# A change to a kernel

A Trainium2 kernel in Tile for eight cores. Each change is traced through the code before it is run; then its result is given, and at the end why.

## The inputs

From the reference program:

~~~python
D_MODEL = 1024
BATCH = 1
SEQ = 512
DEPTH = 2
N_MIXERS = 2
EPS = 1e-6
LRU_WIDTH = 1280
LRU_BLOCKS = 10
LRU_BLOCK_W = LRU_WIDTH // LRU_BLOCKS
LRU_CONV = 4
LRU_C = 8.0
N_HEADS = 16
HEAD_DIM = 64
N_KV = 4
GROUP = N_HEADS // N_KV
N_BRANCH = 3
CMP_BLOCK = 32
CMP_STRIDE = 16
CMP_HIDDEN = 256
SEL_BLOCK = 64
N_SELECT = 8
WINDOW = 512
Q_BLOCK = 64
FORCED_BONUS = 1e4
NEG = -1e30
Q_COLS = N_HEADS * HEAD_DIM
KV_COLS = 2 * N_KV * HEAD_DIM
NSA_IN = Q_COLS + N_BRANCH * KV_COLS + N_BRANCH * N_HEADS
D_FF = 3072
FFN_CONV = 3
kernel_name = "hybrid_rglru_nsa_convffn"
~~~

## The kernel

This version passes the check below.

~~~python
from contextlib import ExitStack
import numpy as np
import ml_dtypes
import concourse.bass as bass
import concourse.tile as tile
from concourse import mybir
BF = mybir.dt.bfloat16
F32 = mybir.dt.float32
A = mybir.AluOpType
AF = mybir.ActivationFunctionType
X = mybir.AxisListType.X
GROUPS = [list(range(8))]
ALLC = ("core_a", "core_b", "hbm")
S = 512
N = 256
EPS = 1e-6
NEG = -1e30
bf16 = ml_dtypes.bfloat16
def input_shard_spec():
    return {
        "lru_w_out": (None, None, ALLC),
        "nsa_norm_g": (None, ALLC),
        "ffn_norm_g": (None, ALLC),
        "final_norm_g": (ALLC,),
        "nsa_w_out": (None, None, ALLC),
        "ffn_conv_w": (None, None, ALLC),
        "ffn_conv_b": (None, ALLC),
        "ffn_w_out": (None, None, ALLC),
    }
def _consts():
    ident = np.eye(128, dtype=np.float32)
    t = np.arange(128)
    tri = np.where(t[None, :] > t[:, None], NEG, 0.0)
    cm = np.zeros((128, 4, 32))
    for qt in range(4):
        tok = qt * 128 + t
        end = 16 * np.arange(32) + 31
        cm[:, qt, :] = np.where(end[None, :] <= tok[:, None], 0.0, NEG)
    cb = np.concatenate([tri, cm.reshape(128, 128)], axis=1).astype(bf16)
    pos = np.arange(S)
    hi, lo = 2 * (pos // 2), pos % 2
    one, zero = np.ones(S), np.zeros(S)
    kaug = np.concatenate([np.stack([one, zero, zero, hi, lo, hi, lo]),
                           np.stack([zero, one, zero, hi, lo, hi, lo])]).astype(bf16)
    b = np.arange(32)
    chi, clo, z32 = 16 * b, np.full(32, 15.5), np.zeros(32)
    caug = np.stack([z32, z32, z32 + 1, chi, clo, chi, clo]).astype(bf16)
    slopes = (2.0 ** (-8.0 * np.arange(1, 17) / 16)).astype(np.float32)
    shi = slopes.astype(bf16).astype(np.float32)
    slo = slopes - shi
    z = np.zeros(16)
    qa = np.stack([z, z, z, shi, shi, slo, slo], axis=1)
    qaug = np.repeat(qa[:, :, None], S, axis=2).astype(bf16)
    return ident.astype(bf16), cb, kaug, caug, np.ascontiguousarray(qaug.reshape(112, S))
def kernel(tc, ins, outs):
    E = mybir.EngineType
    with tc.manual_schedule(engines={E.PE, E.Activation, E.DVE, E.Pool, E.SP}):
        _body(tc, ins, outs)
def _body(tc, ins, outs):
    nc = tc.nc
    out = outs[0]
    pe, ve, sc, gp, sy = nc.tensor, nc.vector, nc.scalar, nc.gpsimd, nc.sync
    sc.preload_act_table_set("natural_log_exp_and_others")
    pidp = gp.partition_id()
    idn, cbn, kaugn, caugn, qaugn = _consts()
    id_d, cb_d = nc.inline_tensor(idn, name="idn"), nc.inline_tensor(cbn, name="cbn")
    ka_d, ca_d, qa_d = (nc.inline_tensor(kaugn, name="kan"), nc.inline_tensor(caugn, name="can"),
                        nc.inline_tensor(qaugn, name="qan"))
    es = ExitStack()
    W = es.enter_context(tc.sbuf_pool(name="W", bufs=1))
    R = es.enter_context(tc.sbuf_pool(name="R", bufs=1))
    wk = es.enter_context(tc.sbuf_pool(name="wk", bufs=2))
    ps = es.enter_context(tc.psum_pool(name="ps", bufs=1))
    def MM(shape=(128, N), dt=F32, tag="mm", name="mm"):
        return ps.tile(list(shape), dt, tag=tag, bufs=6 if tag == "mm" else 2, name=name)
    identt = W.tile([128, 128], BF, name="identt")
    cb = W.tile([128, 256], BF, name="cb")
    cf = W.tile([128, 257], F32, name="cf")
    ident = identt[:]
    tri, cmask = cb[:, 0:128], cb[:, 128:256].rearrange("p (q b) -> p q b", q=4)
    identf, onesf, valid = cf[:, 0:128], cf[:, 128:256], cf[:, 256:257]
    lwx = W.tile([128, 8, 256], BF, name="lwx")
    lwy = W.tile([128, 8, 256], BF, name="lwy")
    gw = W.tile([128, 2, 2, 128], BF, name="gw")
    lwo = W.tile([128, 10, 128], BF, name="lwo")
    fwi = [[W.tile([128, 8, 384], BF, name=f"fwi{h}") for h in range(2)], None]
    fwo = [W.tile([128, 8, 3, 128], BF, name="fwo"), None]
    wq = W.tile([128, 8, 128], BF, name="wq")
    wk12 = W.tile([128, 8, 2, 64], BF, name="wk12")
    wkv0 = W.tile([128, 8, 2, 64], BF, name="wkv0")
    wv12 = W.tile([128, 8, 134], BF, name="wv12")
    wg48 = W.tile([128, 8, 48], BF, name="wg48")
    nwo = W.tile([128, 8, 128], BF, name="nwo")
    w1 = [W.tile([128, 16, 256], BF, name=f"w1{kv}") for kv in range(2)]
    w2 = W.tile([128, 2, 2, 64], BF, name="w2")
    onesb = W.tile([128, 1], BF, name="onesb")
    mhalf = W.tile([128, 2], F32, name="mhalf")
    gcol = W.tile([128, 12], F32, name="gcol")
    fcw = W.tile([128, 2, 4, 3], BF, name="fcw")
    fcd = [W.tile([128, 3, 3, 128], BF, name=f"fcd{l}") for l in range(2)]
    fcwf = W.tile([128, 2, 4, 3], F32, name="fcwf")
    apad = W.tile([128, 3, 2 + S], BF, name="apad")
    ru = [[R.tile([128, 8, N], BF, name=f"ru{c}{b}") for b in range(2)] for c in range(2)]
    rh = [[R.tile([128, 8, N], BF, name=f"rh{s}{c}") for c in range(2)] for s in range(3)]
    rs = [[R.tile([128, 8, 2], F32, name=f"rs{s}{c}") for c in range(2)] for s in range(3)]
    rm = [[R.tile([128, 8, N], BF, name=f"rm{c}{i}") for i in range(3)] for c in range(2)]
    ro = [R.tile([128, 8, N], BF, name=f"ro{c}") for c in range(2)]
    x = ins["x"]
    L = es.enter_context(ExitStack())
    lp = L.enter_context(tc.sbuf_pool(name="lp", bufs=1))
    lx = lp
    xt = [lx.tile([128, 1024], BF, name=f"xt{t}") for t in range(4)]
    sy.dma_start(out=xt[0][:], in_=x[0, 0:128, :])
    sy.dma_start(out=identt[:], in_=id_d[:, :])
    sy.dma_start(out=xt[1][:], in_=x[0, 128:256, :])
    grow = lp.tile([12, 128], BF, name="grow")
    prow = lp.tile([8, 256], BF, name="prow")
    sy.dma_start(out=grow[0:8], in_=ins["lru_norm_g"][0].rearrange("(k c) -> k c", k=8))
    for t in (2, 3):
        sy.dma_start(out=xt[t][:], in_=x[0, t * 128:(t + 1) * 128, :])
    pid = sy.partition_id()
    b0 = (pid % 5) * 256
    lwi = ins["lru_w_in"]
    def load_lw(dst, off):
        for kk in range(2):
            sy.dma_start(out=dst[:, kk * 4:(kk + 1) * 4, :],
                         in_=lwi[0, kk * 512:(kk + 1) * 512, bass.ds(b0 + off, 256)].rearrange("(k p) c -> p k c", p=128))
    sy.dma_start(out=prow[4:5], in_=ins["lru_a_param"][0:1, bass.ds(b0, 256)])
    sy.dma_start(out=prow[0:4], in_=ins["lru_conv_w"][0, :, bass.ds(b0, 256)])
    sy.dma_start(out=prow[5:7], in_=ins["lru_gate_b"][0, :, bass.ds(b0, 256)])
    sy.dma_start(out=prow[7:8], in_=ins["lru_conv_b"][0:1, bass.ds(b0, 256)])
    load_lw(lwx, 1280)
    gp.dma_start(out=grow[8:10], in_=ins["ffn_norm_g"][:, :])
    gp.dma_start(out=grow[10:11], in_=ins["nsa_norm_g"][0:1])
    for g in range(2):
        sy.dma_start(out=gw[:, g], in_=ins["lru_gate_w"][0, g, bass.ds((pid % 5) * 2, 2)].rearrange("b c d -> c b d"))
    load_lw(lwy, 0)
    xo = lp.tile([128, 4, 128], BF, name="xo")
    sy.dma_start(out=xo[:], in_=x[0, :, bass.ds(pid * 128, 128)].rearrange("(t p) c -> p t c", p=128))
    sy.dma_start(out=lwo[:], in_=ins["lru_w_out"][0].rearrange("(b p) d -> p b d", p=128))
    def ffn_loads(l):
        res = []
        for kk in range(4):
            for h in range(2):
                dst = fwi[l][h][:, kk * 2:(kk + 1) * 2, :]
                res.append((dst, ins["ffn_w_in"][l, kk * 256:(kk + 1) * 256, bass.ds(pid * 384 + 3072 * h, 384)].rearrange(
                    "(k p) c -> p k c", p=128), dst[0:1, 0, 0:1]))
        for hh in range(4):
            dst = fwo[l][:, hh * 2:hh * 2 + 2]
            res.append((dst.rearrange("p r i d -> p r (i d)"),
                        ins["ffn_w_out"][l, hh * 768:(hh + 1) * 768].rearrange("(r p i) d -> p r (i d)", p=128, i=3),
                        dst[0:1, 0, 0, 0:1]))
        return res
    for dst, src, _ in ffn_loads(0):
        sy.dma_start(out=dst, in_=src)
    for l in range(2):
        sy.dma_start(out=fcw[:, l, 0:3, :], in_=ins["ffn_conv_w"][l].rearrange("k (p i) -> p k i", i=3))
        sy.dma_start(out=fcw[:, l, 3, :], in_=ins["ffn_conv_b"][l].rearrange("(p i) -> p i", i=3))
    sy.dma_start(out=cb[:], in_=cb_d[:, :])
    nwr = ins["nsa_w_in"][0].rearrange("(k p) c -> p k c", p=128)
    g64 = (pid // 2) * 64
    pend = []
    def later(dst, src, mark):
        pend.append((dst, src, mark))
    def load(n=1):
        for _ in range(n):
            if pend:
                dst, src, mark = pend.pop(0)
                gp.memset(mark, 0.0)
                sy.dma_start(out=dst, in_=src)
    for kk in range(2):
        later(wq[:, 4 * kk:4 * kk + 4], nwr[:, 4 * kk:4 * kk + 4, bass.ds(pid * 128, 128)], wq[0:1, 4 * kk, 0:1])
    later(wg48[:], nwr[:, :, 2560:2608], wg48[0:1, 0, 0:1])
    for br in (1, 2, 0):
        for kv in range(2):
            off = 1024 + 512 * br + 256 * kv
            dst = wkv0[:, :, kv, :] if br == 0 else (wk12[:, :, br - 1, :] if kv == 0 else
                                                    wv12[:, :, (br - 1) * 64:br * 64])
            later(dst, nwr[:, :, bass.ds(g64 + off, 64)], dst[0:1, 0, 0:1])
    for kv in range(2):
        later(w2[:, kv], ins["nsa_cmp_w2"][0, kv].rearrange("(t p) d -> p t d", p=128), w2[0:1, kv, 0, 0:1])
        for j in range(2):
            for ih in range(2):
                dst = w1[kv][64 * j:64 * j + 64, 8 * ih:8 * ih + 8]
                later(dst, ins["nsa_cmp_w1"][0, kv, 1024 * j + 512 * ih:1024 * j + 512 * ih + 512].rearrange(
                    "(i d) h -> d i h", d=64), dst[0:1, 0, 0:1])
    for r in range(2):
        dst = nwo[:, 4 * r:4 * r + 4]
        later(dst, ins["nsa_w_out"][0, 512 * r:512 * r + 512].rearrange("(k p) d -> p k d", p=128), dst[0:1, 0, 0:1])
    for _ in range(3):
        dst, src, _m = pend.pop(0)
        sy.dma_start(out=dst, in_=src)
    shared = [t[:] for s in ru for t in s] + [t[:] for s in rh for t in s] + [t[:] for s in rs for t in s] + \
             [t[:] for s in rm for t in s] + [t[:] for t in ro]
    state = {"i": 0}
    def ag(dst, src, pat="R p f -> S p R f"):
        cc = state["cc"]
        sem = cc.sems[state["i"]]
        state["i"] += 1
        inc = cc.remote_dma_broadcast_einops(dst, src, remote_sem=sem, repeat=pat)
        cc.wait_inc(sem, inc, acquire=[dst])
    warm = lp.tile([128, 512], BF, name="warm", tag="th")
    ve.memset(warm[:], 0.0)
    pw = MM([128, 512], name="pw")
    for _ in range(6):
        pe.matmul(pw[:], warm[:, 0:128], warm[:], start=True, stop=True)
    ve.memset(onesf, 1.0)
    ve.memset(valid, 1.0)
    ve.memset(valid[0:31], 0.0)
    ve.memset(mhalf[:], -0.5)
    ve.memset(onesb[:], 1.0 / 1024)
    xpad = lp.tile([128, 2, 3 + S], BF, name="xpad")
    ve.memset(xpad[:, :, 0:3], 0.0)
    ve.memset(apad[:, :, 0:2], 0.0)
    hs = lp.tile([128, 2, S], F32, name="hs")
    us = [W.tile([128, 2, N], BF, name=f"us{c}") for c in range(2)]
    xT = [lx.tile([128, 8, N], BF, name=f"xT{c}") for c in range(2)]
    gbh = lp.tile([128, 2, 2], F32, name="gbh")
    pcol = lp.tile([128, 2, 8], F32, name="pcol")
    sp = lp.tile([128, 2, 3], F32, name="sp")
    cdiag = lp.tile([128, 2, 4, 128], BF, name="cdiag")
    def gain_cols():
        pg = MM([128, 12], BF, tag="aux", name="pg")
        pe.transpose(pg[:, 0:8], grow[0:8, :], ident[0:8, 0:8])
        ve.tensor_copy(gcol[:, 0:8], pg[:, 0:8])
    def gain_cols2():
        pg = MM([128, 12], BF, tag="aux", name="pg")
        pe.transpose(pg[:, 0:11], grow[0:11, :], ident[0:11, 0:11])
        ve.tensor_copy(gcol[:, 8:11], pg[:, 8:11])
    def lru_cols():
        pp = MM([128, 2, 8], BF, tag="aux", name="pp")
        for b in range(2):
            pe.transpose(pp[:, b, :], prow[:, b * 128:(b + 1) * 128], ident[0:8, 0:8])
        ve.tensor_copy(pcol[:], pp[:])
        ap_ = pcol[:, :, 4]
        ve.scalar_tensor_tensor(sp[:, :, 0], ap_, -1.0, ap_, A.mult, A.max)
    def lru_cols2():
        ap_ = pcol[:, :, 4]
        sc.activation(sp[:, :, 1], sp[:, :, 0], AF.Exp, scale=-1.0)
        sc.activation(sp[:, :, 1], sp[:, :, 1], AF.Ln, bias=1.0)
        for k in range(4):
            gp.tensor_scalar(cdiag[:, 1, k, :], ident, pcol[:, 1, k:k + 1], None, A.mult)
        for k in range(4):
            ve.tensor_scalar(cdiag[:, 0, k, :], ident, pcol[:, 0, k:k + 1], None, A.mult)
    def lru_cols3():
        gp.tensor_scalar(gbh[:], pcol[:, :, 5:7], 0.5, None, A.mult)
        ap_ = pcol[:, :, 4]
        gp.tensor_scalar(sp[:, :, 2], ap_, -1.0, 0.0, A.mult, A.max)
        gp.tensor_tensor(sp[:, :, 2], sp[:, :, 2], sp[:, :, 1], A.add)
        gp.tensor_scalar(sp[:, :, 2], sp[:, :, 2], -4.0, None, A.mult)
    ssx = [lp.tile([128, 2], F32, name=f"ssx{c}") for c in range(2)]
    rcx = [lp.tile([128, 2], F32, name=f"rcx{c}") for c in range(2)]
    def x_tr(c):
        pts = [MM([128, 4, N], BF, name="ptx") for _ in range(2)]
        for t in range(2):
            for d in range(8):
                pe.transpose(pts[d // 4][:, d % 4, t * 128:(t + 1) * 128], xt[2 * c + t][:, d * 128:(d + 1) * 128], ident)
        return pts
    def x_ev(c, pts):
        for d in range(4):
            sc.activation(xT[c][:, d, :], pts[0][:, d, :], AF.Identity, scale=gcol[:, d:d + 1])
            ve.tensor_scalar(xT[c][:, 4 + d, :], pts[1][:, d, :], gcol[:, 4 + d:5 + d], None, A.mult)
    def junk(c):
        return av[c][:].bitcast(BF).rearrange("p b n -> p (b n)")
    def x_sq_act(c):
        sc.activation(junk(0), xt[2 * c][:], AF.Square, scale=1.0 / 32, accum_out=ssx[c][:, 0:1])
    def x_sq_ve(c):
        ve.scalar_tensor_tensor(junk(1), xt[2 * c + 1][:], 1.0 / 1024, xt[2 * c + 1][:], A.mult, A.mult,
                                accum_out=ssx[c][:, 1:2])
    def x_rs(c):
        gp.tensor_scalar(ssx[c][:], ssx[c][:], EPS, None, A.add)
        gp.tensor_tensor(rcx[c][:], ssx[c][:], mhalf[:], A.pow)
    def diag_bc(rc):
        dgs = []
        for t in range(2):
            dg = wk.tile([128, 128], F32, name="dg", bufs=4)
            ve.tensor_scalar(dg[:], identf, rc[:, t:t + 1], None, A.mult)
            dgs.append(dg)
        return dgs
    def mm_bc(dgs):
        pb = MM(tag="aux", name="pb")
        for t in range(2):
            pe.matmul(pb[:, t * 128:(t + 1) * 128], onesf, dgs[t][:], start=True, stop=True)
        rb = wk.tile([128, N], F32, name="rb")
        sc.activation(rb[:], pb[:], AF.Copy)
        return rb
    def post_h(pout, hprev, hnew, c, st, gi, sq_dve=False):
        o = c * N
        ve.tensor_tensor(hnew[:, o:o + N], pout[:], hprev[:, o:o + N], A.add)
        hg = wk.tile([128, N], BF, name="hg")
        ve.tensor_scalar(hg[:], hnew[:, o:o + N], gcol[:, gi:gi + 1], None, A.mult)
        ag(rh[st][c][:], hg[:])
        sq = wk.tile([128, N], BF, name="sq")
        if sq_dve:
            ve.tensor_tensor(sq[:], hnew[:, o:o + N], hnew[:, o:o + N], A.mult)
        else:
            sc.activation(sq[:], hnew[:, o:o + N], AF.Square)
        return sq
    def send_ss(sq, c, st):
        pss = MM([128, 2], tag="aux", name="pss")
        for t in range(2):
            pe.matmul(pss[:, t:t + 1], sq[:, t * 128:(t + 1) * 128], onesb[:], start=True, stop=True)
        sss = wk.tile([128, 2], F32, name="sss")
        ve.tensor_scalar(sss[:], pss[:], EPS / 8, None, A.add)
        ag(rs[st][c][:], sss[:])
    def rstd_col(st, c):
        s1 = wk.tile([128, 2], F32, name="s1")
        ve.tensor_reduce(s1[:], rs[st][c][:].rearrange("p r t -> p t r"), X, A.add)
        rc = wk.tile([128, 2], F32, name="rc")
        gp.tensor_tensor(rc[:], s1[:], mhalf[:], A.pow)
        return rc
    def two_chunks(outp, hprev, hnew, st, gi, steps):
        pa = MM(name="po")
        outp[0](pa, 0, outp[1])
        sqa = post_h(pa, hprev, hnew, 0, st, gi)
        load(2)
        pb_ = MM(name="po")
        outp[2](pb_, 0, outp[1] // 2)
        send_ss(sqa, 0, st)
        outp[2](pb_, outp[1] // 2, outp[1])
        sqb = post_h(pb_, hprev, hnew, 1, st, gi)
        load(2)
        rca = rstd_col(st, 0)
        dga = diag_bc(rca)
        steps(sqb, rca, dga)
    def lru_out(c):
        def f(p, lo, hi):
            order = [(r, b) for b in range(2) for r in range(5)]
            for n in range(lo, hi):
                r, b = order[n]
                pe.matmul(p[:], lwo[:, 2 * r + b, :], ru[c][b][:, r, :], start=(n == 0), stop=(n == 9))
        return f
    def ffn_out(l, c):
        def f(p, lo, hi):
            for n in range(lo, hi):
                i, r = n // 8, n % 8
                pe.matmul(p[:], fwo[l][:, r, i, :], rm[c][i][:, r, :], start=(n == 0), stop=(n == 23))
        return f
    def nsa_out(c):
        def f(p, lo, hi):
            for r in range(lo, hi):
                pe.matmul(p[:], nwo[:, r, :], ro[c][:, r, :], start=(r == 0), stop=(r == 7))
        return f
    def proj(w, c, b):
        p = MM(name="plx")
        for k in range(8):
            pe.matmul(p[:], w[:, k, b * 128:(b + 1) * 128], xT[c][:, k, :], start=(k == 0), stop=(k == 7))
        return p
    xc = [[lp.tile([128, N], BF, name=f"xc{c}{b}") for b in range(2)] for c in range(2)]
    tg = [lp.tile([128, 2, 2, N], F32, name=f"tg{c}") for c in range(2)]
    av = [lp.tile([128, 2, N], F32, name=f"LL{c}") for c in range(2)]
    vv = [lp.tile([128, 2, N], F32, name=f"vv{c}") for c in range(2)]
    bx = [lp.tile([128, 2, N], BF, name=f"bx{c}") for c in range(2)]
    yb = [None, None]
    def x_evac(c, pxs, rb):
        o = c * N
        for b in range(2):
            ve.tensor_tensor(xpad[:, b, 3 + o:3 + o + N], pxs[b][:], rb[:], A.mult)
    def conv_b(c, b):
        o = c * N
        pc = MM(name="pc")
        for k in range(4):
            pe.matmul(pc[:], cdiag[:, b, k, :], xpad[:, b, o + k:o + k + N], start=(k == 0), stop=(k == 3))
        if c == 0:
            sc.activation(xc[c][b][:], pc[:], AF.Identity, bias=pcol[:, b, 7:8])
        else:
            ve.tensor_scalar(xc[c][b][:], pc[:], pcol[:, b, 7:8], None, A.add)
    LLt = av
    pgs = {}
    def gate_mm(c, b):
        pgt = MM([128, 2, N], name="pgt")
        for g in range(2):
            pe.matmul(pgt[:, g, :], gw[:, g, b, :], xc[c][b][:], start=True, stop=True)
        pgs[c, b] = pgt
    def gate_r(c, b):
        sc.activation(tg[c][:, b, 0, :], pgs[c, b][:, 0, :], AF.Tanh, scale=0.5, bias=gbh[:, b, 0:1])
        ve.tensor_scalar(LLt[c][:, b], tg[c][:, b, 0, :], 1.0, sp[:, b, 2:3], A.add, A.mult)
    def gate_i(c, b):
        sc.activation(tg[c][:, b, 1, :], pgs[c, b][:, 1, :], AF.Tanh, scale=0.5, bias=gbh[:, b, 1:2])
    def gate_ev(c, b):
        gate_r(c, b)
        gate_i(c, b)
    ths = [lp.tile([128, 2, N], F32, name=f"th{c}") for c in range(2)]
    tiny = lp.tile([128, 1], F32, name="tiny")
    ve.memset(tiny[:], 1e-36)
    def gates2(c):
        sc.activation(ths[c][:], LLt[c][:], AF.Tanh, scale=-1.0)
        for b in range(2):
            gp.tensor_scalar(tg[c][:, b, 1, :], tg[c][:, b, 1, :], 0.5, 0.5, A.mult, A.add)
            gp.tensor_tensor(bx[c][:, b], tg[c][:, b, 1, :], xc[c][b][:], A.mult)
    def gates3(c):
        sc.activation(vv[c][:], LLt[c][:], AF.Exp, scale=2.0)
        sc.activation(av[c][:], LLt[c][:], AF.Exp)
        ve.scalar_tensor_tensor(vv[c][:], vv[c][:], 1.0, ths[c][:], A.add, A.mult)
    def gates4(c):
        sc.activation(vv[c][:], vv[c][:], AF.Ln, bias=tiny[:])
        sc.activation(vv[c][:], vv[c][:], AF.Exp, scale=0.5)
    def y_evac(c, pys, rb):
        yb[c] = lp.tile([128, 2, N], BF, name=f"yb{c}", tag=f"xt{c}")
        for b in range(2):
            ve.tensor_tensor(yb[c][:, b], pys[b][:], rb[:], A.mult)
    def warm_up(n):
        pw = MM([128, 512], tag="aux", name="pw")
        for _ in range(n):
            pe.matmul(pw[:], warm[:, 0:128], warm[:], start=True, stop=True)
    ve.tensor_copy(identf, ident)
    x_sq_act(0)
    pts = x_tr(0)
    x_sq_ve(0)
    x_sq_act(1)
    gain_cols()
    x_rs(0)
    ptsb = x_tr(1)
    x_ev(0, pts)
    lru_cols()
    dga = diag_bc(rcx[0])
    lru_cols2()
    x_ev(1, ptsb)
    warm_up(3)
    pxs = [proj(lwx, 0, 0)]
    rba = mm_bc(dga)
    lru_cols3()
    sc.activation(junk(0), xt[3][:], AF.Square, scale=1.0 / 32, accum_out=ssx[1][:, 1:2])
    sc.preload_act_table_set("gelu_apprx_tanh_and_others")
    pxs.append(proj(lwx, 0, 1))
    x_evac(0, pxs, rba)
    x_rs(1)
    pxb = [proj(lwx, 1, 0)]
    conv_b(0, 0)
    conv_b(0, 1)
    dgb = diag_bc(rcx[1])
    rbb = mm_bc(dgb)
    gate_mm(0, 0)
    gate_ev(0, 0)
    pxb.append(proj(lwx, 1, 1))
    gate_mm(0, 1)
    x_evac(1, pxb, rbb)
    gate_ev(0, 1)
    gates2(0)
    sc.preload_act_table_set("natural_log_exp_and_others")
    conv_b(1, 0)
    conv_b(1, 1)
    gate_mm(1, 0)
    gate_mm(1, 1)
    gates3(0)
    gates4(0)
    sc.preload_act_table_set("gelu_apprx_tanh_and_others")
    pys = [proj(lwy, 0, b) for b in range(2)]
    pys2 = [proj(lwy, 1, b) for b in range(2)]
    h = wk.tile([128, S], F32, name="h")
    ph = MM([128, 4, 128], BF, tag="aux", name="ph")
    for t in range(4):
        pe.transpose(ph[:, t, :], xo[:, t, :], ident)
    gys = []
    mus = vv
    def gelu_y(c):
        gy = lp.tile([128, 2, N], BF, name="gy", tag=f"xt{2 + c}")
        sc.activation(gy[:], yb[c][:], AF.Gelu_apprx_tanh)
        gys.append(gy)
    cc1 = es.enter_context(ExitStack())
    state["cc"] = cc1.enter_context(tc.collective(replica_groups=GROUPS, shared_outs=shared, sems=len(shared)))
    def scan(c, b):
        o = c * N
        ve.tensor_tensor_scan(hs[:, b, o:o + N], av[c][:, b], mus[c][:, b],
                              0.0 if c == 0 else hs[:, b, o - 1:o], A.mult, A.add)
    def u_send(c, b):
        o = c * N
        ve.tensor_tensor(us[c][:, b, :], hs[:, b, o:o + N], gys[c][:, b], A.mult)
        ag(ru[c][b][:], us[c][:, b, :])
    gp.tensor_copy(fcwf[:], fcw[:])
    y_evac(0, pys, rba)
    ve.tensor_tensor(mus[0][:], mus[0][:], bx[0][:], A.mult)
    scan(0, 0)
    scan(0, 1)
    gelu_y(0)
    u_send(0, 0)
    u_send(0, 1)
    load(2)
    warm_up(11)
    gate_r(1, 0)
    gate_r(1, 1)
    gate_i(1, 0)
    gate_i(1, 1)
    gates2(1)
    y_evac(1, pys2, rbb)
    for i in range(3):
        for k in range(3):
            ve.tensor_scalar(fcd[0][:, i, k, :], ident, fcwf[:, 0, k, i:i + 1], None, A.mult)
    gain_cols2()
    ve.tensor_copy(h[:].rearrange("p (t c) -> p t c", t=4), ph[:])
    h1 = wk.tile([128, S], F32, name="h")
    pa = MM(name="po")
    lru_out(0)(pa, 0, 10)
    sc.preload_act_table_set("natural_log_exp_and_others")
    gates3(1)
    sqa = post_h(pa, h, h1, 0, 0, 8, sq_dve=True)
    warm_up(4)
    send_ss(sqa, 0, 0)
    load(2)
    gates4(1)
    sc.preload_act_table_set("gelu_apprx_tanh_and_others")
    gelu_y(1)
    warm_up(5)
    ve.tensor_tensor(mus[1][:], mus[1][:], bx[1][:], A.mult)
    scan(1, 0)
    u_send(1, 0)
    scan(1, 1)
    u_send(1, 1)
    load(3)
    L.close()
    late = es.enter_context(tc.sbuf_pool(name="late", bufs=1))
    posr = late.tile([16, 2, 2, 64], BF, name="posr")
    b1r = late.tile([4, 128], BF, name="b1r")
    QT = [late.tile([71, S], BF, name=f"QT{h_}") for h_ in range(2)]
    KT = [late.tile([71, S], BF, name=f"KT{h_}") for h_ in range(2)]
    KC = late.tile([71, 32], BF, name="KC")
    C2 = [late.tile([128, 16 + S], BF, name=f"C2{kv}") for kv in range(2)]
    b1c = late.tile([128, 4], F32, name="b1c")
    V = late.tile([128, 4, 2, 65], BF, name="V")
    gts = late.tile([128, 4, 6], F32, name="gts")
    hbc = late.tile([128, 4, 1], F32, name="hbc")
    HID = late.tile([128, 4, 32], BF, name="HID")
    VC = [late.tile([32, 65], BF, name=f"VC{c}") for c in range(2)]
    osend = [late.tile([128, N], BF, name=f"osend{c}") for c in range(2)]
    gfb = late.tile([128, 128], BF, name="gfb")
    def late_smalls():
        for h_ in range(2):
            sy.dma_start(out=QT[h_][64:71, :], in_=qa_d[bass.ds(pid * 14 + 7 * h_, 7), :])
            sy.dma_start(out=KT[h_][64:71, :], in_=ka_d[7 * h_:7 * h_ + 7, :])
        sy.dma_start(out=KC[64:71, :], in_=ca_d[:, :])
        for kv in range(2):
            sy.dma_start(out=posr[:, kv], in_=ins["nsa_cmp_pos"][0, kv].rearrange("(j i) d -> i j d", j=2))
        sy.dma_start(out=b1r[:], in_=ins["nsa_cmp_b1"][0].rearrange("k (t c) -> (k t) c", c=128))
        sy.dma_start(out=gfb[:], in_=ins["final_norm_g"].rearrange("(o c) -> o c", o=1).to_broadcast([128, 128]))
    def ffn_stage(l, st, hooks, loads=((0, 0, 0), (0, 0, 0))):
        rb = [None, None]
        def H(c, n):
            for f in hooks.get((c, n), ()):
                r = f()
                if r is not None:
                    rb[c] = r
        for c in range(2):
            o = c * N
            src = rh[st][c]
            def mm(hf, i):
                p = MM(name="pf")
                for k in range(8):
                    pe.matmul(p[:], fwi[l][hf][:, k, i::3], src[:, k, :], start=(k == 0), stop=(k == 7))
                return p
            def ap(i, p):
                ve.tensor_tensor(apad[:, i, 2 + o:2 + o + N], p[:], rb[c][:], A.mult)
            def conv_g(i):
                pc = MM(name="pfc")
                for k in range(3):
                    pe.matmul(pc[:], fcd[l][:, i, k, :], apad[:, i, o + k:o + k + N], start=(k == 0), stop=(k == 2))
                gl = wk.tile([128, N], BF, name="gl", bufs=3)
                sc.activation(gl[:], pc[:], AF.Gelu_apprx_tanh, bias=fcwf[:, l, 3, i:i + 1])
                return gl
            def fin(i, p, gl):
                bb = wk.tile([128, N], BF, name="bb")
                ve.tensor_tensor(bb[:], p[:], rb[c][:], A.mult)
                m = wk.tile([128, N], BF, name="m", bufs=4)
                ve.tensor_tensor(m[:], gl[:], bb[:], A.mult)
                ag(rm[c][i][:], m[:])
                load(loads[c][i])
            a0 = mm(0, 0)
            H(c, 0)
            a1 = mm(0, 1)
            H(c, 1)
            ap(0, a0)
            b_0 = mm(1, 0)
            H(c, 2)
            ap(1, a1)
            g0 = conv_g(0)
            a2 = mm(0, 2)
            H(c, 3)
            g1 = conv_g(1)
            H(c, 3.5)
            fin(0, b_0, g0)
            b_1 = mm(1, 1)
            ap(2, a2)
            H(c, 4)
            g2 = conv_g(2)
            fin(1, b_1, g1)
            b_2 = mm(1, 2)
            H(c, 5)
            fin(2, b_2, g2)
    late_smalls()
    box = {}
    def lru_b(lo, hi):
        if lo == 0:
            box["p"] = MM(name="po")
        lru_out(1)(box["p"], lo, hi)
        if hi == 10:
            box["sq"] = post_h(box["p"], h, h1, 1, 0, 8)
    def rs0(c):
        box["dg", c] = diag_bc(rstd_col(0, c))
    ffn_stage(0, 0, {(0, 0): [lambda: rs0(0)], (0, 1): [lambda: mm_bc(box["dg", 0]), lambda: lru_b(0, 5)],
                     (0, 2): [lambda: lru_b(5, 10)], (0, 3.5): [lambda: send_ss(box["sq"], 1, 0)],
                     (1, 0): [lambda: rs0(1)], (1, 1): [lambda: mm_bc(box["dg", 1])]}, loads=((0, 2, 2), (0, 0, 0)))
    fwi[1] = [W.tile([128, 8, 384], BF, name=f"fwi{h_}") for h_ in range(2)]
    fwo[1] = W.tile([128, 8, 3, 128], BF, name="fwo")
    def cmp_prep():
        pb1 = MM([128, 36], BF, tag="aux", name="pb1")
        pe.transpose(pb1[:, 32:36], b1r[:], ident[0:4, 0:4])
        for kv in range(2):
            pe.transpose(pb1[:, kv * 16:kv * 16 + 16], posr[:, kv].rearrange("i j d -> i (j d)"), ident[0:16, 0:16])
        ve.tensor_copy(b1c[:], pb1[:, 32:36])
        for kv in range(2):
            ve.tensor_copy(C2[kv][:, 0:16], pb1[:, kv * 16:kv * 16 + 16])
        for br in range(3):
            gp.tensor_copy(wv12[:, :, 128 + 2 * br:130 + 2 * br], wg48[:, :, bass.ds(pidp * 2 + 16 * br, 2)])
        gp.memset(V[:, :, :, 64:65], 1.0)
        for c in range(2):
            gp.memset(VC[c][:, 64:65], 1.0)
    def p_q(c, rb):
        o = c * N
        pq = MM(name="pq")
        for k in range(8):
            pe.matmul(pq[:], wq[:, k, :], rh[1][c][:, k, :], start=(k == 0), stop=(k == 7))
        return pq
    def e_q(c, pq, rb):
        o = c * N
        for h_ in range(2):
            ve.scalar_tensor_tensor(QT[h_][0:64, o:o + N], pq[64 * h_:64 * h_ + 64, :], 0.125,
                                    rb[64 * h_:64 * h_ + 64, :], A.mult, A.mult)
    def p_k(c, w):
        pk = MM(name="pk")
        for k in range(8):
            pe.matmul(pk[:], w[:, k].rearrange("p b d -> p (b d)"), rh[1][c][:, k, :], start=(k == 0), stop=(k == 7))
        return pk
    def e_k(c, pk, rb):
        o = c * N
        for h_ in range(2):
            ve.tensor_tensor(KT[h_][0:64, o:o + N], pk[64 * h_:64 * h_ + 64, :], rb[64 * h_:64 * h_ + 64, :], A.mult)
    def e_kv0(c, p0, rb):
        o = c * N
        for kv in range(2):
            sl = slice(64 * kv, 64 * kv + 64)
            ve.tensor_tensor(C2[kv][0:64, 16 + o:16 + o + N], p0[sl, :], rb[sl, :], A.mult)
            lo = 16 if c == 0 else 0
            sc.activation(C2[kv][64:128, o + lo:o + N], C2[kv][0:64, o + lo + 16:o + N + 16], AF.Copy)
    def p_v(c, rc):
        for t in range(2):
            qt = 2 * c + t
            pv = MM([128, 134], name="pv")
            for k in range(8):
                pe.matmul(pv[:], rh[1][c][:, k, t * 128:(t + 1) * 128], wv12[:, k, :], start=(k == 0), stop=(k == 7))
            sc.activation(V[:, qt, :, 0:64], pv[:, 0:128].rearrange("p (b d) -> p b d", b=2), AF.Identity,
                          scale=rc[:, t:t + 1])
            sc.activation(gts[:, qt, :], pv[:, 128:134], AF.Identity, scale=rc[:, t:t + 1])
        g = gts[:, 2 * c:2 * c + 2, :]
        sc.activation(g, g, AF.Tanh, scale=0.5)
    def gate_fin(c):
        g = gts[:, 2 * c:2 * c + 2, :]
        ve.tensor_scalar(g, g, 0.5, 0.5, A.mult, A.add)
        if c == 0:
            ve.tensor_scalar(gts[:, 0, 0:2], gts[:, 0, 0:2], valid, None, A.mult)
    def cmp_mm(c):
        pc = MM([128, 4, 16], tag="aux", name="pcm")
        for kv in range(2):
            for t in range(2):
                for i in range(16):
                    pe.matmul(pc[:, kv * 2 + t, :], w1[kv][:, i, t * 128:(t + 1) * 128],
                              C2[kv][:, 256 * c + i:256 * c + i + 241:16], start=(i == 0), stop=(i == 15),
                              skip_group_check=True)
        return pc
    def cmp_act(c, pc):
        nn, nb0 = (15, 0) if c == 0 else (16, 15)
        if c == 0:
            ve.tensor_tensor(hbc[:, :, 0], pc[:, :, 0], b1c[:], A.add)
        z = wk.tile([128, 4, 16], F32, name="cz")
        z2 = wk.tile([128, 4, 16], F32, name="cz2")
        zz, y = z[:, :, 0:nn], z2[:, :, 0:nn]
        ve.tensor_tensor(zz, pc[:, :, 16 - nn:16], hbc[:].to_broadcast([128, 4, nn]), A.add)
        ve.tensor_tensor(y, zz, zz, A.mult)
        ve.tensor_scalar(y, y, 0.044715, 1.0, A.mult, A.add)
        ve.tensor_tensor(y, y, zz, A.mult)
        sc.activation(y, y, AF.Tanh, scale=0.7978845608028654)
        units["cmp", c] = y, zz
    def cmp_act2(c):
        nn, nb0 = (15, 0) if c == 0 else (16, 15)
        y, zz = units["cmp", c]
        ve.scalar_tensor_tensor(HID[:, :, nb0:nb0 + nn], y, 1.0, zz, A.add, A.mult)
    def cmp_fin(c):
        nn, nb0 = (15, 0) if c == 0 else (16, 15)
        pkc = MM([64, 32], tag="aux", name="pkc")
        for t in range(2):
            pe.matmul(pkc[:, 0:nn], w2[:, 0, t, :], HID[:, t, nb0:nb0 + nn], start=(t == 0), stop=(t == 1))
        ve.tensor_scalar(KC[0:64, nb0:nb0 + nn], pkc[:, 0:nn], 0.5, None, A.mult)
        nv = nb0 + nn
        pvc = MM([32, 64], tag="aux", name="pvc")
        for t in range(2):
            pe.matmul(pvc[0:nv], HID[:, 2 + t, 0:nv], w2[:, 1, t, :], start=(t == 0), stop=(t == 1))
        sc.activation(VC[c][0:nv, 0:64], pvc[0:nv, :], AF.Copy, scale=0.5)
    units = {}
    def busy(ap2, n=1):
        for _ in range(n):
            pe.matmul(ap2, ident, lwx[:].rearrange("p k c -> p (k c)")[:, 0:ap2.shape[1]], start=True, stop=True,
                      skip_group_check=True)
    def u_S(qt, h_):
        q0, Lk = qt * 128, qt * 128 + 128
        qa = QT[h_][:, q0:Lk]
        mn = late.tile([128, 3], BF, name="mn", bufs=4)
        if qt < 2:
            p = MM([128, 2, Lk], name="sn")
            tiles = [p[:, 0, :], p[:, 1, :]]
        else:
            tiles = [MM([128, Lk], name="sn")[:] for _ in range(2)]
        for br in range(2):
            pe.matmul(tiles[br], qa, KT[br][:, 0:Lk], start=True, stop=False, skip_group_check=True)
            pe.matmul(tiles[br][:, q0:Lk], ident, tri, start=False, stop=True, skip_group_check=True)
        if qt < 2:
            ve.tensor_reduce(mn[:, 0:2], p[:], X, A.max, negate=True)
        else:
            for br in range(2):
                ve.tensor_reduce(mn[:, br:br + 1], tiles[br], X, A.max, negate=True)
        units[qt, h_] = mn
    def u_Sc(qt, hs_=(0, 1)):
        q0, nb = qt * 128, 8 * qt + 7
        scm = MM([128, 2, 32], tag="aux", name="scm")
        for h_ in hs_:
            pe.matmul(scm[:, h_, 0:nb], QT[h_][:, q0:q0 + 128], KC[:, 0:nb], start=True, stop=False, skip_group_check=True)
            pe.matmul(scm[:, h_, 0:nb], ident, cmask[:, qt, 0:nb], start=False, stop=True, skip_group_check=True)
        for h_ in hs_:
            ve.tensor_reduce(units[qt, h_][:, 2:3], scm[:, h_, 0:nb], X, A.max, negate=True)
    def u_M(qt, h_):
        mn = units[qt, h_]
        pm = MM([3, 128], BF, tag="aux", name="pm")
        pe.transpose(pm[:], mn[:], ident)
        sc.activation(QT[h_][64:67, qt * 128:(qt + 1) * 128], pm[:], AF.Copy)
    def u_T(qt, h_):
        q0, Lk, nb = qt * 128, qt * 128 + 128, 8 * qt + 7
        qa = QT[h_][:, q0:Lk]
        pT = late.tile([128, 2, 4, 128], BF, name="pT", bufs=3)
        pC = late.tile([32, 128], BF, name="pC", bufs=3)
        if qt < 2:
            p = MM([128, 2, qt + 1, 128], name="st")
            busy(p[:].rearrange("p a b c -> p (a b c)"))
            tiles = [p[:, 0], p[:, 1]]
        else:
            tiles = [MM([128, qt + 1, 128], name="st")[:] for _ in range(2)]
            busy(tiles[0].rearrange("p a b -> p (a b)"))
        for br in range(2):
            for j in range(qt + 1):
                pe.matmul(tiles[br][:, j, :], KT[br][:, j * 128:(j + 1) * 128], qa, start=True, stop=(j < qt),
                          skip_group_check=True)
            pe.matmul(tiles[br][:, qt, :], tri, ident, start=False, stop=True, skip_group_check=True)
            if qt >= 2:
                sc.activation(pT[:, br, 0:qt + 1, :], tiles[br], AF.Exp)
        if qt < 2:
            sc.activation(pT[:, :, 0:qt + 1, :], p[:], AF.Exp)
        ptc = MM([32, 128], tag="aux", name="ptc")
        pe.matmul(ptc[0:nb, :], KC[:, 0:nb], qa, start=True, stop=False)
        pe.matmul(ptc[0:nb, :], cmask[:, qt, 0:nb], ident, start=False, stop=True)
        sc.activation(pC[0:nb, :], ptc[0:nb, :], AF.Exp)
        units[qt, h_] = (pT, pC)
    pos_ = {}
    def u_V(qt, h_):
        pT, pC = units[qt, h_]
        nb = 8 * qt + 7
        if h_ == 0:
            pos_[qt] = MM([128, 2, 3, 65], name="po4", tag="mm")
            busy(pos_[qt][:].rearrange("p a b c -> p (a b c)"))
        po = pos_[qt]
        pe.matmul(po[:, h_, 0, :], pC[0:nb, :], VC[qt // 2][0:nb, :], start=True, stop=True, skip_group_check=True)
        for br in range(2):
            for j in range(qt + 1):
                pe.matmul(po[:, h_, 1 + br, :], pT[:, br, j, :], V[:, j, br, :], start=(j == 0), stop=(j == qt),
                          skip_group_check=True)
    def u_comb(qt):
        po = pos_[qt]
        scl = late.tile([128, 2, 3, 1], F32, name="scl", bufs=2)
        ve.reciprocal(scl[:, :, :, 0], po[:, :, :, 64])
        ve.tensor_tensor(scl[:, :, :, 0], scl[:, :, :, 0], gts[:, qt, :].rearrange("p (b h) -> p h b", b=3), A.mult)
        tm = late.tile([128, 2, 3, 64], F32, name="tm", bufs=2)
        ve.tensor_tensor(tm[:], po[:, :, :, 0:64], scl[:].to_broadcast([128, 2, 3, 64]), A.mult)
        oc = late.tile([128, 2, 64], BF, name="oc", bufs=2)
        with nc.allow_low_precision(reason="a sum of three terms, rounded once to bf16"):
            ve.tensor_reduce(oc[:], tm[:].rearrange("p h b d -> p h d b"), X, A.add)
        units["o", qt] = oc
    def u_o(qt):
        pot = MM([128, 128], BF, tag="aux", name="pot")
        pe.transpose(pot[:], units["o", qt][:].rearrange("p h d -> p (h d)"), ident)
        sc.activation(osend[qt // 2][:, (qt % 2) * 128:(qt % 2) * 128 + 128], pot[:], AF.Copy)
    h3 = wk.tile([128, S], F32, name="h")
    nsa = {}
    def nsa_steps(sqb, rca, dga):
        sc.preload_act_table_set("exp_and_others")
        pq = p_q(0, None)
        send_ss(sqb, 1, 1)
        pend.extend(ffn_loads(1))
        load(2)
        p0 = p_k(0, wkv0)
        rba = mm_bc(dga)
        pk = p_k(0, wk12)
        for i in range(3):
            for k in range(3):
                ve.tensor_scalar(fcd[1][:, i, k, :], ident, fcwf[:, 1, k, i:i + 1], None, A.mult)
        e_kv0(0, p0, rba)
        e_q(0, pq, rba)
        p_v(0, rca)
        e_k(0, pk, rba)
        pc = cmp_mm(0)
        cmp_act(0, pc)
        nsa["rcb"] = rstd_col(1, 1)
        u_S(0, 0)
        u_S(0, 1)
        cmp_act2(0)
        dgb = diag_bc(nsa["rcb"])
        u_S(1, 0)
        pq = p_q(1, None)
        cmp_fin(0)
        u_S(1, 1)
        rbb = mm_bc(dgb)
        p0 = p_k(1, wkv0)
        u_Sc(0)
        u_Sc(1)
        e_q(1, pq, rbb)
        pk = p_k(1, wk12)
        for qt in range(2):
            for h_ in range(2):
                u_M(qt, h_)
        load(2)
        e_kv0(1, p0, rbb)
        u_T(0, 0)
        e_k(1, pk, rbb)
        gate_fin(0)
        u_T(0, 1)
        u_T(1, 0)
        u_S(2, 0)
        u_V(0, 0)
        u_V(0, 1)
        u_comb(0)
        u_T(1, 1)
        pc = cmp_mm(1)
        cmp_act(1, pc)
        u_V(1, 0)
        u_V(1, 1)
        u_comb(1)
        p_v(1, nsa["rcb"])
        u_o(0)
        cmp_act2(1)
        cmp_fin(1)
        u_S(2, 1)
        u_o(1)
        ag(ro[0][:], osend[0][:])
        load(2)
        u_Sc(2)
        u_M(2, 0)
        u_M(2, 1)
        u_S(3, 0)
        u_S(3, 1)
        gate_fin(1)
        u_Sc(3)
        u_T(2, 0)
        u_M(3, 0)
        u_M(3, 1)
        load(2)
        u_T(2, 1)
        u_V(2, 0)
        pa = MM(name="po")
        nsa_out(0)(pa, 0, 8)
        sqa = post_h(pa, h2, h3, 0, 2, 9)
        u_T(3, 0)
        u_V(2, 1)
        send_ss(sqa, 0, 2)
        u_comb(2)
        load(2)
        u_T(3, 1)
        u_V(3, 0)
        u_V(3, 1)
        u_comb(3)
        u_o(2)
    def tail_o():
        u_o(3)
        ag(ro[1][:], osend[1][:])
        nsa["dg"] = diag_bc(rstd_col(2, 0))
        sc.preload_act_table_set("gelu_apprx_tanh_and_others")
        load(99)
    h2 = wk.tile([128, S], F32, name="h")
    cmp_prep()
    two_chunks((ffn_out(0, 0), 24, ffn_out(0, 1)), h1, h2, 1, 10, nsa_steps)
    h3n = late.tile([128, 4, 128], F32, name="h3n")
    def second_collective():
        cc1.close()
        sh = [t[:] for s in rm for t in s] + [t[:] for s in ru for t in s] + [rs[2][1][:]]
        state["cc"] = es.enter_context(tc.collective(replica_groups=GROUPS, shared_outs=sh, sems=11))
        state["i"] = 0
    def out_b():
        p = MM(name="po")
        nsa_out(1)(p, 0, 8)
        nsa["sq"] = post_h(p, h2, h3, 1, 2, 9)
        second_collective()
    def ss_b():
        send_ss(nsa["sq"], 1, 2)
    def rs_b():
        nsa["dgb"] = diag_bc(rstd_col(2, 1))
    def h3_t(t):
        pn = MM([128, 128], tag="aux", name="pn")
        pe.transpose(pn[:], h3[:, t * 128:(t + 1) * 128], identf)
        sc.activation(h3n[:, t, :], pn[:], AF.Copy)
    ffn_stage(1, 2, {(0, 0): [tail_o], (0, 1): [lambda: mm_bc(nsa["dg"])], (0, 3): [out_b], (0, 3.5): [ss_b],
                     (0, 5): [lambda: h3_t(0), lambda: h3_t(1)], (1, 0): [rs_b], (1, 1): [lambda: mm_bc(nsa["dgb"])],
                     (1, 2): [lambda: h3_t(2), lambda: h3_t(3)]})
    def rfin(t):
        return ru[t // 2][t % 2]
    def fin_mm(t):
        c, o = t // 2, (t % 2) * 128
        po = MM([128, 128], name="pof")
        for n in range(24):
            i, r = n // 8, n % 8
            pe.matmul(po[:], rm[c][i][:, r, o:o + 128], fwo[1][:, r, i, :], start=(n == 0), stop=(n == 23))
        return po
    def fin_send(t, po):
        hf = late.tile([128, 128], F32, name="hf", bufs=2)
        ve.tensor_tensor(hf[:], po[:], h3n[:, t, :], A.add)
        sq = late.tile([128, 128], F32, name="sqf", bufs=2)
        sa = late.tile([128, 1], F32, name="sa", bufs=2)
        sc.activation(sq[:], hf[:], AF.Square, scale=1.0 / 32, accum_out=sa[:])
        msg = late.tile([128, 65], F32, name="msg", bufs=4)
        ve.tensor_tensor(msg[:].bitcast(BF)[:, 0:128], hf[:], gfb[:], A.mult)
        ve.tensor_scalar(msg[:, 64:65], sa[:], EPS / 8, None, A.add)
        ag(rfin(t)[:].bitcast(F32)[:, :, 0:65], msg[:])
    rcs = {}
    def recv_a(t):
        s1 = late.tile([128, 1], F32, name="s1f", bufs=2)
        ve.tensor_reduce(s1[:], rfin(t)[:].bitcast(F32)[:, :, 64], X, A.add)
        rcs[t] = late.tile([128, 1], F32, name="rcf", bufs=3)
        gp.tensor_tensor(rcs[t][:], s1[:], mhalf[:, 0:1], A.pow)
    def recv_b(t):
        ob = late.tile([128, 8, 128], BF, name="ob", bufs=3)
        if t == 3:
            ve.tensor_scalar(ob[:, 0:5], rfin(t)[:, 0:5, 0:128], rcs[t][:], None, A.mult)
            sc.activation(ob[:, 5:8], rfin(t)[:, 5:8, 0:128], AF.Identity, scale=rcs[t][:])
        else:
            ve.tensor_scalar(ob[:], rfin(t)[:, :, 0:128], rcs[t][:], None, A.mult)
        sy.dma_start(out=out[0, t * 128:(t + 1) * 128, :], in_=ob[:].rearrange("p r c -> p (r c)"))
    fin_send(0, fin_mm(0))
    fin_send(1, fin_mm(1))
    recv_a(0)
    fin_send(2, fin_mm(2))
    recv_b(0)
    recv_a(1)
    fin_send(3, fin_mm(3))
    recv_b(1)
    recv_a(2)
    recv_a(3)
    recv_b(2)
    recv_b(3)
    es.close()
~~~

## The check

Each version is built for the chip and then run in the instruction-level simulator with its race detector on. The run must end, and the outputs must be finite and agree with the reference within bounds. A version can fail by a data race, a semaphore race, a deadlock, NaN or inf, wrong values, a read of memory that it has not written, or a refusal by the build. The simulator fills memory that was never written with NaN and refuses most reads of bytes that still belong to an earlier tile. Tile gives a tile its slot at its first write; tiles of one tag take their slots in the order in which the code first writes them, while other ready work may be reordered; a deadlock over slots is found when the kernel is built.

## Change 1, to the kernel above

~~~diff
--- before.py
+++ after.py
@@ -125,11 +125,12 @@
         for kk in range(2):
             sy.dma_start(out=dst[:, kk * 4:(kk + 1) * 4, :],
                          in_=lwi[0, kk * 512:(kk + 1) * 512, bass.ds(b0 + off, 256)].rearrange("(k p) c -> p k c", p=128))
-    sy.dma_start(out=prow[4:5], in_=ins["lru_a_param"][0:1, bass.ds(b0, 256)])
-    sy.dma_start(out=prow[0:4], in_=ins["lru_conv_w"][0, :, bass.ds(b0, 256)])
-    sy.dma_start(out=prow[5:7], in_=ins["lru_gate_b"][0, :, bass.ds(b0, 256)])
-    sy.dma_start(out=prow[7:8], in_=ins["lru_conv_b"][0:1, bass.ds(b0, 256)])
     load_lw(lwx, 1280)
+    b0p = (pidp % 5) * 256
+    gp.dma_start(out=prow[4:5], in_=ins["lru_a_param"][0:1, bass.ds(b0p, 256)])
+    gp.dma_start(out=prow[0:4], in_=ins["lru_conv_w"][0, :, bass.ds(b0p, 256)])
+    gp.dma_start(out=prow[5:7], in_=ins["lru_gate_b"][0, :, bass.ds(b0p, 256)])
+    gp.dma_start(out=prow[7:8], in_=ins["lru_conv_b"][0:1, bass.ds(b0p, 256)])
     gp.dma_start(out=grow[8:10], in_=ins["ffn_norm_g"][:, :])
     gp.dma_start(out=grow[10:11], in_=ins["nsa_norm_g"][0:1])
     for g in range(2):
@@ -187,7 +188,7 @@
     for r in range(2):
         dst = nwo[:, 4 * r:4 * r + 4]
         later(dst, ins["nsa_w_out"][0, 512 * r:512 * r + 512].rearrange("(k p) d -> p k d", p=128), dst[0:1, 0, 0:1])
-    for _ in range(3):
+    for _ in range(2):
         dst, src, _m = pend.pop(0)
         sy.dma_start(out=dst, in_=src)
     shared = [t[:] for s in ru for t in s] + [t[:] for s in rh for t in s] + [t[:] for s in rs for t in s] + \
@@ -236,8 +237,6 @@
         ve.scalar_tensor_tensor(sp[:, :, 0], ap_, -1.0, ap_, A.mult, A.max)
     def lru_cols2():
         ap_ = pcol[:, :, 4]
-        sc.activation(sp[:, :, 1], sp[:, :, 0], AF.Exp, scale=-1.0)
-        sc.activation(sp[:, :, 1], sp[:, :, 1], AF.Ln, bias=1.0)
         for k in range(4):
             gp.tensor_scalar(cdiag[:, 1, k, :], ident, pcol[:, 1, k:k + 1], None, A.mult)
         for k in range(4):
@@ -250,16 +249,19 @@
         gp.tensor_scalar(sp[:, :, 2], sp[:, :, 2], -4.0, None, A.mult)
     ssx = [lp.tile([128, 2], F32, name=f"ssx{c}") for c in range(2)]
     rcx = [lp.tile([128, 2], F32, name=f"rcx{c}") for c in range(2)]
-    def x_tr(c):
+    def x_tr(c, mid=None):
         pts = [MM([128, 4, N], BF, name="ptx") for _ in range(2)]
         for t in range(2):
             for d in range(8):
                 pe.transpose(pts[d // 4][:, d % 4, t * 128:(t + 1) * 128], xt[2 * c + t][:, d * 128:(d + 1) * 128], ident)
+            if t == 0 and mid is not None:
+                mid()
         return pts
     def x_ev(c, pts):
-        for d in range(4):
+        for d in range(3):
             sc.activation(xT[c][:, d, :], pts[0][:, d, :], AF.Identity, scale=gcol[:, d:d + 1])
-            ve.tensor_scalar(xT[c][:, 4 + d, :], pts[1][:, d, :], gcol[:, 4 + d:5 + d], None, A.mult)
+        for d in (4, 5, 6, 7, 3):
+            ve.tensor_scalar(xT[c][:, d, :], pts[d // 4][:, d % 4, :], gcol[:, d:d + 1], None, A.mult)
     def junk(c):
         return av[c][:].bitcast(BF).rearrange("p b n -> p (b n)")
     def x_sq_act(c):
@@ -361,10 +363,7 @@
         pc = MM(name="pc")
         for k in range(4):
             pe.matmul(pc[:], cdiag[:, b, k, :], xpad[:, b, o + k:o + k + N], start=(k == 0), stop=(k == 3))
-        if c == 0:
-            sc.activation(xc[c][b][:], pc[:], AF.Identity, bias=pcol[:, b, 7:8])
-        else:
-            ve.tensor_scalar(xc[c][b][:], pc[:], pcol[:, b, 7:8], None, A.add)
+        ve.tensor_scalar(xc[c][b][:], pc[:], pcol[:, b, 7:8], None, A.add)
     LLt = av
     pgs = {}
     def gate_mm(c, b):
@@ -405,20 +404,21 @@
             pe.matmul(pw[:], warm[:, 0:128], warm[:], start=True, stop=True)
     ve.tensor_copy(identf, ident)
     x_sq_act(0)
-    pts = x_tr(0)
+    pts = x_tr(0, gain_cols)
     x_sq_ve(0)
-    x_sq_act(1)
-    gain_cols()
     x_rs(0)
     ptsb = x_tr(1)
     x_ev(0, pts)
+    x_sq_act(1)
     lru_cols()
     dga = diag_bc(rcx[0])
-    lru_cols2()
+    sc.activation(sp[:, :, 1], sp[:, :, 0], AF.Exp, scale=-1.0)
+    sc.activation(sp[:, :, 1], sp[:, :, 1], AF.Ln, bias=1.0)
     x_ev(1, ptsb)
-    warm_up(3)
+    warm_up(2)
     pxs = [proj(lwx, 0, 0)]
     rba = mm_bc(dga)
+    lru_cols2()
     lru_cols3()
     sc.activation(junk(0), xt[3][:], AF.Square, scale=1.0 / 32, accum_out=ssx[1][:, 1:2])
     sc.preload_act_table_set("gelu_apprx_tanh_and_others")
@@ -428,14 +428,14 @@
     pxb = [proj(lwx, 1, 0)]
     conv_b(0, 0)
     conv_b(0, 1)
-    dgb = diag_bc(rcx[1])
-    rbb = mm_bc(dgb)
     gate_mm(0, 0)
     gate_ev(0, 0)
+    dgb = diag_bc(rcx[1])
+    gate_mm(0, 1)
+    rbb = mm_bc(dgb)
+    gate_ev(0, 1)
     pxb.append(proj(lwx, 1, 1))
-    gate_mm(0, 1)
     x_evac(1, pxb, rbb)
-    gate_ev(0, 1)
     gates2(0)
     sc.preload_act_table_set("natural_log_exp_and_others")
     conv_b(1, 0)
@@ -504,6 +504,10 @@
     ve.tensor_tensor(mus[1][:], mus[1][:], bx[1][:], A.mult)
     scan(1, 0)
     u_send(1, 0)
+    box = {}
+    def rs0(c):
+        box["dg", c] = diag_bc(rstd_col(0, c))
+    rs0(0)
     scan(1, 1)
     u_send(1, 1)
     load(3)
@@ -576,28 +580,26 @@
             H(c, 3)
             g1 = conv_g(1)
             H(c, 3.5)
+            ap(2, a2)
             fin(0, b_0, g0)
             b_1 = mm(1, 1)
-            ap(2, a2)
             H(c, 4)
             g2 = conv_g(2)
             fin(1, b_1, g1)
             b_2 = mm(1, 2)
             H(c, 5)
+            H(c, 5.5)
             fin(2, b_2, g2)
     late_smalls()
-    box = {}
     def lru_b(lo, hi):
         if lo == 0:
             box["p"] = MM(name="po")
         lru_out(1)(box["p"], lo, hi)
         if hi == 10:
             box["sq"] = post_h(box["p"], h, h1, 1, 0, 8)
-    def rs0(c):
-        box["dg", c] = diag_bc(rstd_col(0, c))
-    ffn_stage(0, 0, {(0, 0): [lambda: rs0(0)], (0, 1): [lambda: mm_bc(box["dg", 0]), lambda: lru_b(0, 5)],
+    ffn_stage(0, 0, {(0, 0): [lambda: mm_bc(box["dg", 0])], (0, 1): [lambda: lru_b(0, 5)],
                      (0, 2): [lambda: lru_b(5, 10)], (0, 3.5): [lambda: send_ss(box["sq"], 1, 0)],
-                     (1, 0): [lambda: rs0(1)], (1, 1): [lambda: mm_bc(box["dg", 1])]}, loads=((0, 2, 2), (0, 0, 0)))
+                     (0, 5): [lambda: rs0(1)], (1, 0): [lambda: mm_bc(box["dg", 1])]}, loads=((0, 2, 2), (0, 0, 0)))
     fwi[1] = [W.tile([128, 8, 384], BF, name=f"fwi{h_}") for h_ in range(2)]
     fwo[1] = W.tile([128, 8, 3, 128], BF, name="fwo")
     def cmp_prep():
@@ -698,6 +700,9 @@
         for _ in range(n):
             pe.matmul(ap2, ident, lwx[:].rearrange("p k c -> p (k c)")[:, 0:ap2.shape[1]], start=True, stop=True,
                       skip_group_check=True)
+    def idle(n):
+        t = MM([128, 512], name="idle")
+        busy(t[:], n)
     def u_S(qt, h_):
         q0, Lk = qt * 128, qt * 128 + 128
         qa = QT[h_][:, q0:Lk]
@@ -841,12 +846,14 @@
         p_v(1, nsa["rcb"])
         u_o(0)
         cmp_act2(1)
+        idle(2)
         cmp_fin(1)
         u_S(2, 1)
         u_o(1)
         ag(ro[0][:], osend[0][:])
         load(2)
         u_Sc(2)
+        idle(2)
         u_M(2, 0)
         u_M(2, 1)
         u_S(3, 0)
@@ -857,6 +864,7 @@
         u_M(3, 0)
         u_M(3, 1)
         load(2)
+        idle(1)
         u_T(2, 1)
         u_V(2, 0)
         pa = MM(name="po")
@@ -870,14 +878,15 @@
         u_T(3, 1)
         u_V(3, 0)
         u_V(3, 1)
+        nsa["rc"] = rstd_col(2, 0)
         u_comb(3)
         u_o(2)
+        load(99)
     def tail_o():
         u_o(3)
         ag(ro[1][:], osend[1][:])
-        nsa["dg"] = diag_bc(rstd_col(2, 0))
+        nsa["dg"] = diag_bc(nsa["rc"])
         sc.preload_act_table_set("gelu_apprx_tanh_and_others")
-        load(99)
     h2 = wk.tile([128, S], F32, name="h")
     cmp_prep()
     two_chunks((ffn_out(0, 0), 24, ffn_out(0, 1)), h1, h2, 1, 10, nsa_steps)
@@ -900,8 +909,8 @@
         pn = MM([128, 128], tag="aux", name="pn")
         pe.transpose(pn[:], h3[:, t * 128:(t + 1) * 128], identf)
         sc.activation(h3n[:, t, :], pn[:], AF.Copy)
-    ffn_stage(1, 2, {(0, 0): [tail_o], (0, 1): [lambda: mm_bc(nsa["dg"])], (0, 3): [out_b], (0, 3.5): [ss_b],
-                     (0, 5): [lambda: h3_t(0), lambda: h3_t(1)], (1, 0): [rs_b], (1, 1): [lambda: mm_bc(nsa["dgb"])],
+    ffn_stage(1, 2, {(0, 0): [tail_o, lambda: mm_bc(nsa["dg"])], (0, 2): [out_b], (0, 3.5): [ss_b],
+                     (0, 5): [lambda: h3_t(0), lambda: h3_t(1)], (0, 5.5): [rs_b], (1, 0): [lambda: mm_bc(nsa["dgb"])],
                      (1, 2): [lambda: h3_t(2), lambda: h3_t(3)]})
     def rfin(t):
         return ru[t // 2][t % 2]
~~~

### Trace

1. The hunks in order:
 - The four `prow` loads move from `sy` to `gp`, with offset `b0p` from `pidp`, after `load_lw(lwx, 1280)`.
 - Two `pend` entries are issued at once instead of three.
 - `lru_cols2` loses its Exp/Ln pair, which becomes inline code.
 - `x_tr` takes a `mid` callback. `x_ev` gives plane 3 of `pts[0]` to `ve`.
 - `conv_b` always evacuates on `ve`.
 - Startup order changes: `gain_cols`, `x_sq_act(1)`, `lru_cols2`, `dgb`/`rbb`, `gate_mm(0, 1)`, and `warm_up(2)`.
 - `box`/`rs0` move up, and `rs0(0)` runs before `scan(1, 1)`.
 - In `ffn_stage`, `ap(2, a2)` moves before `fin(0, ...)` and a hook point 5.5 appears. Both hook tables change.
 - `idle(n)` is new, tag "mm", called three times.
 - `rstd_col(2, 0)` and `load(99)` move into `nsa_steps`. `out_b` moves from (0,3) to (0,2), and `rs_b` to (0,5.5).

2. `prow` loads. Does the offset belong to the issuing engine? `pidp = gp.partition_id()` is read at the top of `_body`, and `b0p = (pidp % 5) * 256` is used only in `gp.dma_start`. The largest offset is 1024, so the slice ends at 1280, the width. Rows 4, 0..3, 5..6 and 7 fill all eight rows. The reader is `pe.transpose(pp[:, b, :], prow[...])` in `lru_cols`, later in program order, so Tile gives it waits on those DMAs. No cast occurs if the source is bf16, and a cast on this queue is allowed anyway.

3. The `pend` count. Entries: wq 2, wg48 1, branches 6, then per kv one w2 and four w1 (10), nwo 2; total 21. With two popped, 19 remain: 0 wg48, 1–6 branches, 7 w2[0], 8–11 w1[0], 12 w2[1], 13–16 w1[1], 17–18 nwo. Does each load still precede its reader? Calls before `ffn_stage(0)` are 2+2+3 = 7, so entries 0–6 are written. `cmp_prep` reads `wg48` and adds columns 128.. to `wv12`; both are in. `ffn_stage(0)` adds 4 (7–10), `two_chunks` adds 2+2 (11–14), and the first `load(2)` in `nsa_steps` takes 15 and 16. `cmp_mm(0)`, the first reader of `w1`, comes after that. The next `load(2)`, after `u_M`, takes 17 and 18, well before `nsa_out(0)`. The shift by one leaves no reader ahead of its load.

4. `ffn_loads(1)`: twelve entries are appended after both `ffn_out` calls have been written. Three later `load(2)` calls take six, and the moved `load(99)` takes six, before `ffn_stage(1, ...)`. The slots of `fwi[1]` and `fwo[1]` belonged to layer 0, whose last readers are `ffn_stage(0)` and `ffn_out(0, 1)`, earlier in program order. The first writing memset can therefore get its slot.

5. Startup PSUM. Each `ptx` tile is 4·256·2 = 2048 bytes, one bank. One `pw` plus four `ptx` make five of six "mm" slots; `pxs[0]` takes a sixth or a freed one, and all four `ptx` have their evacuations written before it. `gain_cols` inside `x_tr(0)` uses "aux", so it never touches a `ptx` bank. `gcol[:, 0:8]` is written before `x_ev(0)`.

6. `x_ev`: do `sc` and `ve` now meet in one bank? `sc` reads planes 0–2 of `pts[0]` while `ve` reads plane 3 last, `pts[3 // 4][:, 3, :]`. The Trainium skill's PSUM page says that two engines in one bank and quadrant at once collide, reads against reads included. Both accesses go to the same tile, and Tile serializes same-bank accesses of two engines within a tensor, so `ve` follows `sc`. Planes 0..7 of `xT` are each written once: 0,1,2 by `sc`, 4,5,6,7,3 by `ve`.

7. Statistics. `x_rs(0)` needs both columns of `ssx[0]`: `x_sq_act(0)` and `x_sq_ve(0)` come before. `x_rs(1)` needs `x_sq_act(1)` and the inline Square of `xt[3]`; both still precede it. Exp reads `sp[:, :, 0]` from `lru_cols()`, Ln follows, and `lru_cols3` reads column 1 after that. Both functions run before the gelu table set is loaded. `cdiag` is built by `lru_cols2` before `conv_b(0, 0)`.

8. `conv_b` on `ve` with a PSUM input and a [128,1] scalar is a legal form, one PSUM tensor input, SBUF output. In the gate reorder `pxb[0]`, the `pc` tiles and two `pgt` are at most four live at once, since the `pc` tiles are evacuated directly. `rbb` exists before `x_evac(1, pxb, rbb)`. The two `rb` slots hold `rba` and `rbb` until the `y_evac` calls; the next `rb` comes in `ffn_stage(0)`.

9. `rs0(0)` early. `ve.tensor_reduce` waits for `rs[0][0]` from all cores. Can cores wait on each other? Every core issues `send_ss(sqa, 0, 0)` earlier in its program, and that send depends on `ru[0]` only, sent earlier still. `u_send(1, 1)`, which is held behind, is not needed for it. No cycle. `dg` has four slots and the first four tiles are dead by then.

10. Hook tables. Stage 0: (0,0) returns `rb` before `ap(0, a0)`. `rs0(1)` at (0,5) follows `send_ss(box["sq"], 1, 0)` at 3.5, and `mm_bc(box["dg", 1])` runs at (1,0). Stage 1: `tail_o` returns None and sets `nsa["dg"]` from `nsa["rc"]`, then `mm_bc` returns `rb`. `rs_b` at 5.5 follows `ss_b` at 3.5 and precedes (1,0). `ap(2, a2)` still precedes `conv_g(2)`.

11. `out_b` at (0,2): the live "mm" tiles are `a1`, `b_0` and `po`. `ag(ro[1], ...)` was issued in `tail_o`. The send of `rh[2][1]` is still in the first collective; then `second_collective()` resets the index. After it come rs[2][1], six `rm` and four `ru`: 11 sends, matching `sems=11`. `fin(0, ...)`, the first `rm` send, is still after the switch. `h3_t(0)` at (0,5) reads finished `h3`.

12. `idle`: [128,512] fp32 is one bank, and `busy` reads `lwx` viewed as 2048 columns, 0:512, loaded at the start. Could six slots be held at a call? At the first, `po4` for qt 0 and 1 is already combined and the `pv`, `sn` tiles evacuated. At the second and third, every earlier score tile has its reader written before. `po4` of qt 2 starts after the last `idle`. The tile is never read, so its own writes end its life.

13. `nsa["rc"]`: `rc` has two slots; it takes `rca`'s, last read by `p_v(0)`. `rs_b` takes that of `rcb`, last read by `p_v(1)`. `rs[2][0]` was sent after `u_V(2, 1)`, before the reduce, on every core.

14. Weighing: no step ended in a fault. The riskiest new access is the shared `pts[0]` read by `sc` and `ve`, closed by the per-tensor bank tracking on `pts[d // 4][:, d % 4, :]`. The next is the early wait in `rs0(0)`, closed by the earlier `send_ss(sqa, 0, 0)`. The internals of the collective close are not printed, which leaves some doubt. The forecast is that the version passes.

Verdict before the run: it passes the check (chance of passing: 88 in 100).

### Result

The version passed the check.

## Why change 1 passed

A near version read memory that it had not written, or went out of bounds:

~~~text
concourse.bass_interp.WorkerFailure: Worker process crashed during simulation: 3 (exit code 1), 4 (exit code 1), 5 (exit code 1), 6 (exit code 1), 8 (exit code 1)
Worker 3 raised RuntimeError: Attempt to read data for sbuf tensor fwi0_903 (id: 159) accessed memory that's potentially conflicting with
- fwi0_118 (line 86, id: 13)
(The other workers' errors are in this exception's `raised`, and on stderr.)
~~~

From that version to this one:

~~~diff
--- before.py
+++ after.py
@@ -882,4 +882,5 @@
         u_comb(3)
         u_o(2)
+        load(99)
     def tail_o():
         u_o(3)
@@ -887,5 +888,4 @@
         nsa["dg"] = diag_bc(nsa["rc"])
         sc.preload_act_table_set("gelu_apprx_tanh_and_others")
-        load(99)
     h2 = wk.tile([128, S], F32, name="h")
     cmp_prep()
~~~

The easiest place to break is the weight load for layer 1. `ffn_stage` runs `a0 = mm(0, 0)` before `H(c, 0)`, so anything in `tail_o` comes after the first read of `fwi[1][0]`.

Popping two entries instead of three leaves 19 queued. Seven go before `ffn_stage(0, ...)`, four inside it and four in `two_chunks`, which leaves four. The five `load(2)` calls in `nsa_steps` take ten: those four and six from `ffn_loads(1)`, i.e. both halves for kk 0, 1 and 2. The kk 3 slice, k = 6 and 7, and `fwo[1]` are still queued.

With `load(99)` in `tail_o`, `mm(0, 0)` reads `src[:, 6, :]` and `src[:, 7, :]` against an unloaded part of `fwi[1][0]`. That part still holds layer 0's bytes. The message names this pair: a read of `fwi0_903` conflicting with `fwi0_118`. The line `load(99)` at the end of `nsa_steps` comes before `ffn_stage(1, ...)` and closes it.

The kernel before change 1 had 18 left, so its ten slots reached seven `ffn_loads(1)` entries, the seventh being kk 3 of half 0; `load(99)` in `tail_o` then still preceded `mm(1, 0)`. The deciding rule, refusal of bytes of an earlier tile, comes from the message and the stated check.

On a chip. No chip run of this version is shown, and a pass in the simulator leaves that open.

The trace in hindsight. Step 4 decided it: six of the twelve entries go out in the three later `load(2)` calls and six in `load(99)`, "before `ffn_stage(1, ...)`". Recounted, that is right, as are the 19 entries of step 3, the 11 sends of step 11 and the slots of step 13. 

Step 4 did not say that `a0 = mm(0, 0)` precedes the hook, so it passed over why the move was needed, and step 14 ranked the `pts[0]` bank sharing first. The result settles the doubt that step 14 left over the unprinted close of the first collective, as far as the simulator goes.

To carry over. When a change alters how many queued loads are issued early, recount which slices are still queued at the first matmul of the stage that reads them, including matmuls that run before the stage's first hook.
